# A change to a kernel

A Trainium2 kernel in Tile. Each change is traced through the code before it is run; then its result is given, and at the end why.

## The inputs

From the reference program:

~~~python
D_MODEL = 1024
BATCH = 1
SEQ = 512
DEPTH = 2
N_A = DEPTH // 2
N_B = DEPTH - N_A
POOL_WINDOWS = (2, 4, 8, 16)
POOL_GROUPS = len(POOL_WINDOWS)
GC = D_MODEL // POOL_GROUPS
N_HEADS = 16
HEAD_DIM = D_MODEL // N_HEADS
D_FF = 4 * D_MODEL
Q_BLOCK = 128
EPS = 1e-6
kernel_name = "yoco_pool_stickbreak_trunk"
_drawn_inputs = setup_inputs
def setup_inputs(seed: int = 0) -> dict:
    key = jax.random.key(seed)
    ks = jax.random.split(key, 16)
    D, HD = D_MODEL, N_HEADS * HEAD_DIM
    nrm = lambda k, shape, fan_in: jax.random.normal(k, shape, jnp.float32) * (fan_in ** -0.5)
    gain = lambda k, shape: 1.0 + 0.05 * jax.random.normal(k, shape, jnp.float32)
    return {
        "x": jax.random.normal(ks[0], (BATCH, SEQ, D), jnp.float32),
        "pool_w": nrm(ks[1], (N_A, POOL_GROUPS, GC, GC), GC),
        "pool_scale": 0.5 + jax.random.uniform(ks[2], (N_A, D), jnp.float32),
        "w_q": nrm(ks[3], (N_B, D, HD), D),
        "w_kv": nrm(ks[4], (D, 2 * HD), D),
        "kv_norm_g": gain(ks[5], (D,)),
        "w_o": nrm(ks[6], (N_B, HD, D), HD),
        "w_up": nrm(ks[7], (DEPTH, D, D_FF), D),
        "w_down": nrm(ks[8], (DEPTH, D_FF, D), D_FF),
        "mix_pre_g": gain(ks[9], (DEPTH, D)),
        "mix_post_g": gain(ks[10], (DEPTH, D)),
        "mlp_pre_g": gain(ks[11], (DEPTH, D)),
        "mlp_post_g": gain(ks[12], (DEPTH, D)),
    }
def setup_inputs(seed=0):
    import zlib
    import numpy as np
    out = dict(_drawn_inputs(seed))
    spreads = {}
    factors = {}
    for name, (base, spread) in spreads.items():
        noise = np.random.default_rng([zlib.crc32(name.encode()), seed]).standard_normal(out[name].shape)
        drawn = base * np.exp(spread * noise) if base else spread * noise
        out[name] = __import__('jax').numpy.asarray(drawn.astype(out[name].dtype))
    for name, factor in factors.items():
        out[name] = (out[name] * factor).astype(out[name].dtype)
    return out
~~~

## The kernel

This version passes the check below.

~~~python
from contextlib import ExitStack, nullcontext
from functools import partial
import numpy as np
import concourse.bass as bass
import concourse.tile as tile
from concourse import mybir
from concourse._compat import with_exitstack
F32 = mybir.dt.float32
F32R = mybir.dt.float32r
ACT = mybir.ActivationFunctionType
ALU = mybir.AluOpType
P = 128
D = 1024
S = 512
T = S // P
KC = D // P
FF = 4096
NJ = FF // P
GRP = 4
GROUPS = (2, 3, 3, 3, 3)
MOST = max(GROUPS)
HEADS = 16
HD = 64
PAIRS = HEADS // 2
WINDOWS = (2, 4, 8, 16)
EPS = 1e-6
TINY = 1e-24
TS = [slice(t * P, (t + 1) * P) for t in range(T)]
NS = [slice(0, 512), slice(512, 1024)]
SEG = {3: (0, 512), 2: (512, 384), 1: (896, 256), 0: (1152, 128)}
NSEG = 1280
MIX_ORDER = [
    (w[0], [int(w[1:])] if w[0] == "z" else [int(c) for c in w[1:]])
    for w in """z13 q00 q01 v0 r1 b0 q1 z3 p02 p00 v1 c02 e1 r0 c00 p01 b1 e0 p12 w0 c01 p10 c12 p11 c10 w1 m00 q2
    m01 c11 v2 s00 f10 f11 b2 q3 p21 g00 p22 s01 v3 g01 m11 c22 V0 b3 c21 f21 m10 a00 i0 g11 s11 k0 p32
    s10 p31 g10 m21 c32 c31 V1 a01 S00 f31 a11 p20 S01 a10 p30 S11 W0 m31 g21 S10 n00 c20 W1 c30 t00 f20
    n01 m20 s31 n10 h00 n11 i1 t01 l00 t11 s20 t10 f30 g31 m30 h10 k1 h01 h11 l01 s30 l10 s21 l11 i2 V3
    z6 u0 V2 g30 i3 a31 a21 S31 a30 S21 u1 g20 S30 a20 W3 S20 k2 n30 u2 W2 n31 n21 n20 t21 k3 t31 h21
    t30 h31 t20 l21 u3 h30 l31 h20 l30 l20""".split()
]
ATT_ORDER = [
    (w[0], int(w[1]), [int(c) for c in w[2:]])
    for w in """V001 K0 V02 P0 V03 S0 P1 T0 V101 S1 A0 P2 T1 V123 A1 S2 P3 T2 O00123 A2 S3 P4 V201 T3 A3
    S4 P5 T4 V223 S5 A4 P6 V301 T5 S6 A5 V323 P7 T6 E1""".split()
]
END_ORDER = [
    (w if w.startswith("d7") else w.rstrip("0123456789"), [int(c) for c in w if c.isdigit() and not w.startswith("d7")])
    for w in """D6 R0 R1 z1 z0 x01 z2 x00 x02 y02 sc0 A60 y01 y00 x11 oc60 A61 y11 x10 od60 E01 y10
    mu0 oc61 x12 E00 y12 od61 sc1 T00 hh6 T02 T01 ah00 O00 ah02 d7h ah01 O01 hl6 al02 F01 mu1 E11 ov01
    T11 al00 T10 ah11 al01 F11 ah10 al11 T12 A70 al10 ah12 d7l al12 ov00 A71 oc70 od70 O10 oc71 od71 F00
    ov10 hh7 O11 hl7 G01 ov11 G00 ev01 G11 ev00 s01 E10 ev11 s00 g01 s11 F10 V0 g00 G10 a01 O20 a00 S01
    ev10 S00 O21 ov20 s10 W0 g11 O30 V1 ov21 n01 g10 n00 t01 a11 t00 h01 O31 ov30 a10 S11 E20 ov31 i1
    l01 F20 S10 k1 G20 i0 W1 E21 ev20 R3 n11 k0 s20 F21 t11 h00 g20 G21 R2 E31 h11 l00 ev21 F31 n10 l11
    s21 t10 G31 h10 g21 V2 E30 ev31 a20 s31 F30 l10 S20 G30 a21 i2 u0 ev30 S21 k2 s30 W2 g31 V3 n20 g30
    u1 n21 a31 i3 a30 S31 k3 t20 S30 t21 h20 u2 W3 n31 l20 n30 h21 t31 t30 h31 l21 u3 h30 l31 l30""".split()
]
R_SCALE, R_MIX_POST0, R_MLP_PRE0, R_MLP_POST0, R_MIX_POST1, R_MLP_POST1 = range(6)
C_MIX_PRE0, C_KV, C_MIX_PRE1, C_MLP_PRE1 = range(4)
@with_exitstack
def trunk(ctx, tc, x, consts, grow, pw, wup, wdn, wq, wk, wv, wo, out):
    nc = tc.nc
    pool = lambda name, bufs=1, **kw: ctx.enter_context(tc.tile_pool(name=name, bufs=bufs, **kw))
    keep = pool("keep")
    work = pool("work")
    wts = pool("wts")
    psum = pool("psum", 8, space=bass.MemoryType.PSUM)
    dram = pool("dram", space=bass.MemoryType.DRAM)
    nc.scalar.preload_act_table_set("sigmoid_and_others")
    uid = [0]
    def name(s):
        uid[0] += 1
        return f"{s}{uid[0]}"
    def ps():
        return psum.tile([P, 512], F32, tag="ps", name=name("ps"))
    xt = [keep.tile([P, D], F32, tag=f"x{t}", name=f"x{t}") for t in range(T)]
    eye = keep.tile([P, P + 4 * KC], F32, tag="eye", name="eye")
    ident, gc = eye[:, :P], eye[:, P:]
    for n in NS:
        nc.sync.dma_start(xt[0][:, n], x[TS[0], n])
    mhalf = keep.tile([P, 1], F32, tag="mhalf", name="mhalf")
    nc.vector.memset(mhalf, -0.5)
    xn3 = work.tile([P, 3, D], F32, tag="xn3", name="xn3")
    turn = [0]
    def xn_tile():
        turn[0] += 1
        return xn3[:, turn[0] % 3]
    def spare_tile():
        return work.tile([P, D], F32, tag="spare", name=name("spare"))
    def gain_row(r, t=None):
        t = work.tile([P, D], F32, tag="grow", name=name("grow")) if t is None else t
        nc.sync.dma_start(t, grow[r : r + 1, :].broadcast_to((P, D)))
        return t
    behind, latest = {}, {}
    def weight(src, tiles, scaled=None):
        raw = wts.tile([P, D], F32, tag="raw", bufs=2, name=name("raw"))
        nc.sync.dma_start(raw, src)
        def later(engine):
            return tc.issue_after(behind[engine].ins) if engine in behind else nullcontext()
        if scaled is not None:
            with later("pool"):
                scaled(raw)
        hi, lo = tiles
        with later("act"):
            nc.scalar.copy(hi, raw)
        with later("dve"):
            nc.vector.tensor_tensor(out=lo, in0=raw, in1=hi.bitcast(F32), op=ALU.subtract)
        return hi, lo
    def gains(lo, n):
        def scaled(raw):
            for k in range(n):
                c = raw[:, k * D // n : (k + 1) * D // n]
                nc.scalar.mul(c, c, gc[:, lo + k : lo + k + 1])
        return scaled
    gate, queue, made, ahead, dn_pool, att_pool = [False], [], {}, 4, [None], [None]
    def want(key, src, scaled=None):
        queue.append((key, src, scaled))
    def place(k):
        if k[0] == "dn":
            return dn_pool[0].pop(0)
        if k == ("o", 6):
            both = att_pool[0].tile([P, 2, D], F32R, tag="v", bufs=2, name=name("w"))
        else:
            count[0] += 1
            fourth = k[0] in "vkqo" and count[0] % 4 == 0 or k[0] == "up" and k[2] == 1
            both = wts.tile([P, 2, D], F32R, tag="wx" if fourth else "w", bufs=1 if fourth else 3, name=name("w"))
        return [both[:, 0], both[:, 1]]
    apart, kept, going = [], {}, []
    def split_apart(mp):
        if going and going[0] is not None and going[0][1] == 3:
            k, _, raw, hi, _ = going.pop(0)
            kept[k] = dram.tile([2, P, D], F32, tag=f"kept{len(kept)}", name=name("kept"))
            for n, t in enumerate((hi.bitcast(F32), raw)):
                latest["sp"] = nc.sync.dma_start(kept[k][n], t)
        if apart:
            k, src, scaled = apart.pop(0)
            n = len(apart) % 5
            if n < 3:
                raw = mp.tile([P, D], F32, tag="apart", bufs=3, name=name("apart"))
            else:
                raw = spare_tile() if n == 3 else work.tile([P, D], F32, tag="grow", name=name("apart"))
            with tc.issue_after(latest["sp"].ins) if "sp" in latest else nullcontext():
                nc.sync.dma_start(raw, src)
            going.append([k, 0, raw, None, scaled])
        for x in going:
            k, n, raw, hi, scaled = x
            if n == 1:
                if scaled is not None:
                    scaled(raw)
            elif n == 2:
                hi = x[3] = apart_hi[0][:, len(kept) % 2]
                nc.scalar.copy(hi, raw)
                nc.vector.tensor_tensor(out=raw, in0=raw, in1=hi.bitcast(F32), op=ALU.subtract)
            x[1] += 1
    count, apart_hi = [0], [None]
    def make():
        k, src, scaled = queue.pop(0)
        if k in kept:
            made[k] = place(k)
            for n, t in enumerate(made[k]):
                latest["sp"] = nc.sync.dma_start(t.bitcast(F32), kept[k][n])
            return
        made[k] = weight(src, place(k), scaled)
    def fill(n=1):
        if gate[0]:
            behind.update(latest)
        for _ in range(n):
            if queue and len(made) < ahead and (queue[0][0][0] != "dn" or dn_pool[0]):
                make()
    def get(key):
        while key not in made:
            make()
        return made.pop(key)
    for l in range(2):
        if l == 1:
            n = len(queue)
            for what, i, part in ATT_ORDER:
                if what == "V" and 0 in part:
                    for h in range(2):
                        want(("v", i, h), wv[i, h], gains(C_KV * KC + 4 * h, 4))
                elif what == "P":
                    want(("k", i), wk[i], gains(C_KV * KC, KC))
                    want(("q", i), wq[i], gains(C_MIX_PRE1 * KC, KC))
                elif what == "O" or what == "E":
                    for c in range(2 * i, 2 * i + 2 if what == "O" else PAIRS):
                        want(("o", c), wo[c])
            apart.extend(x for x in queue[n:] if x[0] not in [("o", c) for c in range(2)])
            queue[n - GRP : n + GRP] = queue[n : n + GRP] + queue[n - GRP : n]
        for j in range(NJ):
            want(("up", l, j), wup[l, j])
        for j in range(NJ - GRP, NJ):
            want(("dn", l, j), wdn[l, j])
    def split(src, hi, lo):
        latest["act"] = nc.scalar.copy(hi, src)
        latest["dve"] = nc.vector.tensor_tensor(out=lo, in0=src, in1=hi.bitcast(F32), op=ALU.subtract)
    def square_sum(src, junk, st, col):
        latest["act"] = nc.scalar.activation(junk, src, ACT.Square, scale=D**-0.5, accum_out=st[:, col : col + 1])
    def total(st, col, eps, op=ALU.add):
        nc.gpsimd.tensor_scalar(
            out=st[:, col + 2 : col + 3], in0=st[:, col : col + 1], scalar1=st[:, col + 1 : col + 2],
            scalar2=eps, op0=ALU.add, op1=op,
        )
    def power(st, col):
        r = st[:, col + 3 : col + 4]
        latest["pool"] = nc.gpsimd.tensor_tensor(out=r, in0=st[:, col + 2 : col + 3], in1=mhalf, op=ALU.pow)
        return r
    def mm3(dst, ah, al, bh, bl, start, stop):
        nc.tensor.matmul(dst, ah, bh, start=start, stop=False)
        nc.tensor.matmul(dst, ah, bl, start=False, stop=False)
        nc.tensor.matmul(dst, al, bh, start=False, stop=stop)
    xnh = keep.tile([P, KC, S], F32R, tag="xnh", name="xnh")
    xnl = keep.tile([P, KC, S], F32R, tag="xnl", name="xnl")
    mlp_eps, normed_by, early = {}, {}, []
    class Update:
        def __init__(self, t, gpost, scaled, eps=EPS, gpre=None, final=False, xn=None, gcol=None):
            self.t, self.gpost, self.scaled, self.eps = t, gpost, scaled, eps
            self.gpre, self.gcol, self.final = gpre, gcol, final
            self.xn = xn_tile() if xn is None else xn
            self.st = keep.tile([P, 8], F32, tag=f"stat{t}", bufs=4, name=name("stat"))
            self.cuts = NS
            if final and t == T - 1:
                self.cuts, self.scaled = [NS[0], slice(512, 768), slice(768, 1024)], xn_tile()
        def squares_of(self, n, y):
            square_sum(y, self.xn[:, self.cuts[n]], self.st, (0, 1, 4)[n])
            if n == 1 and len(self.cuts) > 2:
                total(self.st, 0, self.eps)
        def product(self, n, y):
            cut = self.cuts[n]
            nc.vector.tensor_tensor(out=self.scaled[:, cut], in0=y, in1=self.gpost[:, cut], op=ALU.mult)
        def square(self, n, y):
            self.squares_of(n, y)
            self.product(n, y)
        def first_rstd(self):
            if len(self.cuts) == 2:
                total(self.st, 0, self.eps)
            else:
                both = self.st[:, 2:3]
                nc.gpsimd.tensor_tensor(out=both, in0=both, in1=self.st[:, 4:5], op=ALU.add)
            self.r = power(self.st, 0)
        def add_part(self, n):
            x, cut = xt[self.t], self.cuts[n]
            latest["dve"] = nc.vector.scalar_tensor_tensor(
                out=x[:, cut], in0=self.scaled[:, cut], scalar=self.r, in1=x[:, cut], op0=ALU.mult, op1=ALU.add
            )
        def squares_of_x(self, n):
            cut = self.cuts[n]
            square_sum(xt[self.t][:, cut], self.xn[:, cut], self.st, 4 + n)
        def add(self):
            self.first_rstd()
            for n, cut in enumerate(self.cuts):
                self.add_part(n)
                if self.final:
                    nc.sync.dma_start(out[TS[self.t], cut], xt[self.t][:, cut])
                else:
                    self.squares_of_x(n)
        def rstd(self):
            normed_by[self.t] = self
            if self.gpre is None and self.gcol is None:
                total(self.st, 4, EPS)
            else:
                total(self.st, 4, TINY, ALU.max)
            self.r = power(self.st, 4)
        def homogeneous_eps(self):
            m, q, r = self.st[:, 6:7], self.st[:, 0:1], self.r
            e = mlp_eps[self.t] = keep.tile([P, 1], F32, tag=f"eps{self.t}", bufs=2, name=name("eps"))
            nc.vector.tensor_scalar(out=q, in0=m, scalar1=EPS, scalar2=r, op0=ALU.add, op1=ALU.mult)
            nc.vector.tensor_scalar(out=q, in0=q, scalar1=r, scalar2=None, op0=ALU.mult)
            nc.vector.scalar_tensor_tensor(out=e, in0=q, scalar=EPS, in1=q, op0=ALU.mult, op1=ALU.mult)
        def norm_part(self, n):
            src, dst = xt[self.t][:, n], self.xn[:, n]
            if self.gpre is None:
                latest["act"] = nc.scalar.mul(dst, src, self.r)
            else:
                latest["dve"] = nc.vector.scalar_tensor_tensor(
                    out=dst, in0=src, scalar=self.r, in1=self.gpre[:, n], op0=ALU.mult, op1=ALU.mult
                )
        def norm(self):
            for n in NS:
                self.norm_part(n)
        def transposes(self, h):
            pt = ps()
            for c in range(4):
                k = 4 * h + c
                nc.tensor.transpose(pt[:, TS[c]], self.xn[:, k * P : (k + 1) * P], ident)
            return pt
        def parts(self, h, pt):
            ks = slice(4 * h, 4 * h + 4)
            return pt.rearrange("p (k c) -> p k c", k=4), xnh[:, ks, TS[self.t]], xnl[:, ks, TS[self.t]]
        def high(self, h, pt):
            v, hi, lo = self.parts(h, pt)
            if self.gcol is None:
                latest["act"] = nc.scalar.copy(hi, v)
                return
            for c in range(4):
                k = self.gcol + 4 * h + c
                latest["act"] = nc.scalar.mul(hi[:, c], v[:, c], gc[:, k : k + 1])
        def low(self, h, pt):
            v, hi, lo = self.parts(h, pt)
            if self.gcol is None:
                latest["dve"] = nc.vector.tensor_tensor(out=lo, in0=v, in1=hi.bitcast(F32), op=ALU.subtract)
                return
            for c in range(4):
                k = self.gcol + 4 * h + c
                latest["dve"] = nc.vector.scalar_tensor_tensor(
                    out=lo[:, c], in0=v[:, c], scalar=gc[:, k : k + 1], in1=hi[:, c].bitcast(F32),
                    op0=ALU.mult, op1=ALU.subtract,
                )
        def transpose(self):
            for h in range(2):
                pt = self.transposes(h)
                self.high(h, pt)
                self.low(h, pt)
    pending = {}
    def need(*tiles):
        for t in tiles:
            if t in pending:
                pending.pop(t).transpose()
    def contract(lhs, w, y, first, update=None, tiles=range(T), soon=False):
        last = len(lhs) - 1
        ups = {}
        for t in tiles:
            up = ups[t] = update(t, y[t]) if update is not None else None
            cuts = up.cuts if up is not None else NS
            pds = [ps()[:, : cut.stop - cut.start] for cut in cuts]
            def product(n, cs):
                for c in cs:
                    (lh, ll), (wh, wl) = lhs[c], w[c]
                    mm3(
                        pds[n], lh[:, TS[t]], ll[:, TS[t]], wh[:, cuts[n]], wl[:, cuts[n]],
                        c == 0, c == last,
                    )
            def evacuate(n):
                part = y[t][:, cuts[n]]
                if first:
                    nc.scalar.copy(part, pds[n])
                else:
                    nc.vector.tensor_tensor(out=part, in0=pds[n], in1=part, op=ALU.add)
                if up is not None:
                    up.square(n, part)
            normed = up is not None and not up.final
            if t == 0:
                product(0, range(last))
                product(1, range(last))
                product(0, [last])
            else:
                product(0, range(last + 1))
            if normed and t == T - 1 and not soon:
                ups[0].transpose()
            evacuate(0)
            if normed and t > 0:
                ups[t - 1].rstd()
                ups[t - 1].norm()
            if t == 0:
                product(1, [last])
            elif normed and t == T - 1:
                product(1, [0])
                ups[1].transpose()
                product(1, range(1, last + 1))
            else:
                product(1, range(last + 1))
                if normed and soon and t == 2:
                    ups[0].transpose()
            evacuate(1)
            for n in range(2, len(cuts)):
                product(n, range(last + 1))
                evacuate(n)
            if up is None:
                fill()
            else:
                up.add()
                if normed and t == T - 2:
                    behind.update(latest)
        if normed:
            ups[T - 1].rstd()
            ups[T - 1].norm()
            for t in (T - 2, T - 1):
                pending[t] = ups[t]
    def y_tiles():
        return [work.tile([P, D], F32, tag=f"y{t}", name=name(f"y{t}")) for t in range(T)]
    class Seven:
        PRODUCTS = (
            (0, "r11", "w11", 0, 0), (1, "s3", "t3", 1, 1), (0, "s2", "t2", 1, 0), (1, "r22", "t4", 1, 0),
            (0, "s1", "t1", 1, 1), (2, "r12", "w21", 0, 0), (0, "s4", "w22", 0, 1),
        )
        def __init__(self, l, first, n, mp):
            self.l, self.first, self.n, self.mp = l, first, n, mp
            self.banks, self.written, self.operands = {}, None, {}
        def load(self, second):
            n = self.n
            if second:
                w = self.w2 = xn3
            else:
                w = self.w1 = self.mp.tile([P, MOST, D], F32, tag="w1", name=name("w1"))
            src = wdn[self.l, self.first : self.first + 2 * n].rearrange("(n k) p d -> k p n d", k=2)
            nc.sync.dma_start(w[:, :n], src[1 if second else 0])
        def squares(self):
            self.r = self.mp.tile([P, 2, MOST, S], F32, tag="r", bufs=2, name=name("r"))
        def part(self, b):
            return self.r[:, b % 2, b // 2]
        def left(self, i):
            n, key = self.n, self.PRODUCTS[i][1]
            lo, hi = slice(0, S // 2), slice(S // 2, S)
            r11, r21, r12, r22 = (self.r[:, k, :n, h] for k in range(2) for h in (lo, hi))
            if i == 0:
                self.s1 = self.mp.tile([P, MOST, S // 2], F32, tag="s1", name=name("s1"))
            s1 = self.s1[:, :n]
            sub = lambda out, x, y, op=ALU.subtract: nc.vector.tensor_tensor(out=out, in0=x, in1=y, op=op)
            if key == "s3":
                sub(s1, r21, r22, ALU.add)
                sub(r21, r11, r21)
                sub(r11, s1, r11)
            elif key == "r22":
                sub(r11, r12, r11)
            src = {"r11": r11, "s3": r21, "s2": r11, "r22": r22, "s1": s1, "r12": r12, "s4": r11}[key]
            a = self.mp.tile([P, 2, MOST, S // 2], F32R, tag="a", bufs=2, name=name("a"))
            split(src, a[:, 0, :n], a[:, 1, :n])
            return a
        def right(self, i):
            n, key = self.n, self.PRODUCTS[i][2]
            w11, w12, w21, w22 = (w[:, :n, h] for w in (self.w1, self.w2) for h in NS)
            if i == 0:
                self.e = self.mp.tile([P, MOST, 512], F32, tag="e", name=name("e"))
            e = self.e[:, :n]
            combine = lambda out, x, y, op=ALU.subtract: nc.vector.tensor_tensor(out=out, in0=x, in1=y, op=op)
            if key == "t3":
                combine(e, w22, w12)
            elif key == "t2":
                combine(e, e, w11, ALU.add)
            elif key == "t4":
                combine(e, w21, e)
            elif key == "t1":
                combine(w12, w12, w11)
            src = {"w11": w11, "t3": e, "t2": e, "t4": e, "t1": w12, "w21": w21, "w22": w22}[key]
            w = self.mp.tile([P, 2, MOST, 512], F32R, tag="w", bufs=2, name=name("w"))
            split(src, w[:, 0, :n], w[:, 1, :n])
            return w
        def make(self, i):
            self.operands[i] = self.left(i), self.right(i)
        def product(self, i, y, first):
            a, w = self.operands.pop(i)
            at, _, _, tokens, half = self.PRODUCTS[i]
            start = at not in self.banks
            if start:
                self.banks[at] = [ps(), ps()]
            for t, bank in enumerate(self.banks[at]):
                for q in range(self.n):
                    for k, (x, z) in enumerate(((0, 0), (0, 1), (1, 0))):
                        nc.tensor.matmul(
                            bank, a[:, x, q, TS[t]], w[:, z, q], start=start and q == 0 and k == 0,
                            stop=q == self.n - 1 and k == 2, skip_group_check=True,
                        )
                part = y[2 * tokens + t][:, NS[half]]
                if first and (tokens, half, t) not in first:
                    nc.scalar.copy(part, bank)
                    first.add((tokens, half, t))
                else:
                    nc.vector.tensor_tensor(out=part, in0=bank, in1=part, op=ALU.add)
    def mlp(l, mp, update):
        gate[0] = False
        y = y_tiles()
        firsts = [2 * sum(GROUPS[:g]) for g in range(len(GROUPS))]
        plain = 2 * sum(GROUPS)
        groups = [Seven(l, firsts[g], n, mp) for g, n in enumerate(GROUPS)]
        steps = [n for n in range(1, 34)] if l == 0 else []
        squares = []
        written = {None}
        def up(j, pu=None):
            if pu is None:
                pu = ps()
                up_block(pu, get(("up", l, j)), slice(0, S))
            if j < plain:
                g = max(g for g, f in enumerate(firsts) if f <= j)
                r = groups[g].part(j - firsts[g])
            else:
                r = mp.tile([P, S], F32, tag="rp", name=name("rp"))
            nc.scalar.activation(r, pu, ACT.Relu)
            nc.scalar.activation(r, r, ACT.Square)
            if j >= plain:
                if j < plain + 3:
                    if j == plain:
                        squares.append(mp.tile([P, 3, 2, S], F32R, tag="r", bufs=2, name=name("sq")))
                    a = squares[0][:, j - plain]
                else:
                    a = work.tile([P, 2, S], F32R, tag="spare", name=name("sq"))
                split(r, a[:, 0], a[:, 1])
                squares.append((a[:, 0], a[:, 1]))
        entering = dict(normed_by)
        groups[0].load(0)
        groups[0].squares()
        if l == 0:
            apart_hi[0] = wts.tile([P, 2, D], F32R, tag="wx", name=name("wx"))
        need(0, 1)
        n0 = 2 * GROUPS[0]
        first = early[:]
        while len(first) < n0:
            first.append((ps(), get(("up", l, len(first)))))
        for j, (pu, w) in enumerate(first):
            if j == n0 - 1:
                need(2, 3)
                groups[0].load(1)
            if j >= len(early):
                up_block(pu, w, slice(0, S // 2))
        early.clear()
        for j, (pu, w) in enumerate(first):
            up_block(pu, w, slice(S // 2, S))
            up(j, pu)
            fill()
        with tc.issue_after(latest["act"].ins), tc.issue_after(latest["dve"].ins):
            for i in range(2):
                groups[0].make(i)
        for g, group in enumerate(groups):
            coming = groups[g + 1] if g + 1 < len(groups) else None
            if coming:
                coming.squares()
            ups = list(range(firsts[g + 1], firsts[g + 1] + 2 * GROUPS[g + 1]) if coming else range(plain, NJ))
            if g == 0:
                up(ups.pop(0))
                fill()
            else:
                with tc.issue_after(latest["dve"].ins):
                    while entering:
                        entering.popitem()[1].homogeneous_eps()
            for i in range(7):
                group.product(i, y, written if g == 0 else None)
                if 7 * g + i in steps:
                    with tc.issue_after(latest["act"].ins), tc.issue_after(latest["dve"].ins):
                        split_apart(mp)
                if ups:
                    up(ups.pop(0))
                if i + 2 < 7:
                    group.make(i + 2)
                    if i + 2 == 4 and coming:
                        coming.load(0)
                    if i + 2 == 6 and coming:
                        coming.load(1)
                elif coming:
                    coming.make(i + 2 - 7)
                elif i == 5:
                    piece = lambda tag, k, bufs=1: mp.tile([P, k, D], F32R, tag=tag, bufs=bufs, name=name("dn"))
                    w, e, x = piece("w1", 3), piece("e", 1), piece("w", 3, 2)
                    c, d = (piece("apart", 1, 3)[:, 0] for _ in range(2))
                    dn_pool[0] = [[w[:, 0], w[:, 1]], [w[:, 2], e[:, 0]], [c, d], [x[:, 0], x[:, 1]]]
                if l == 0:
                    behind.update(latest)
                fill()
        assert not apart and not going
        gpost = gain_row((R_MLP_POST0, R_MLP_POST1)[l])
        count[0] = 0
        w = [get(("dn", l, j)) for j in range(plain, NJ)]
        dn_pool[0] = None
        fill(ahead)
        with tc.manual_schedule(engines={mybir.EngineType.PE}):
            contract(squares[1:], w, y, False, lambda t, y: update(t, y, gpost))
    def up_block(pu, w, cols):
        wh = w[0].rearrange("p (k c) -> p k c", k=KC)
        wl = w[1].rearrange("p (k c) -> p k c", k=KC)
        for k in range(KC):
            nc.tensor.matmul(pu[:, cols], wh[:, k, :], xnh[:, k, cols], start=k == 0, stop=False)
            nc.tensor.matmul(pu[:, cols], wh[:, k, :], xnl[:, k, cols], start=False, stop=False)
            nc.tensor.matmul(pu[:, cols], wl[:, k, :], xnh[:, k, cols], start=False, stop=k == KC - 1)
    with tc.tile_pool(name="mix0", bufs=1, reuse_waits="tile") as mp:
        warm = mp.tile([P, 512], mybir.dt.bfloat16, tag="warm", name="warm")
        nc.gpsimd.memset(warm, 0.0)
        BW = P + max(WINDOWS)
        bands = [mp.tile([P, 4 * BW], F32, tag=f"band{i}", name=f"band{i}") for i in range(2)]
        row = mp.tile([P, D], F32, tag="row", name="row")
        nc.vector.memset(row, 0.0)
        ones = mp.tile([P, P], F32, tag="ones", name="ones")
        nc.gpsimd.memset(ones, 1.0)
        nc.sync.dma_start(row[:1], grow[R_SCALE : R_SCALE + 1, :])
        at = P + 4 * KC
        nc.sync.dma_start(bands[0], consts[:, at : at + 4 * BW])
        nc.sync.dma_start(xt[1], x[TS[1], :])
        nc.sync.dma_start(eye, consts[:, :at])
        wpool = [mp.tile([P, D], F32, tag=f"pw{i}", name=f"pw{i}") for i in range(2)]
        nc.sync.dma_start(wpool[0], pw[0])
        nc.sync.dma_start(bands[1], consts[:, at + 4 * BW :])
        nc.sync.dma_start(wpool[1], pw[1])
        nc.sync.dma_start(xt[2], x[TS[2], :])
        nc.sync.dma_start(xt[3], x[TS[3], :])
        gpost = gain_row(R_MIX_POST0)
        gpre0 = gain_row(R_MLP_PRE0, spare_tile())
        scale = mp.tile([P, D], F32, tag="scale", name="scale")
        junk = mp.tile([P, D], F32, tag="junk", name="junk")
        pwarm = ps()
        left, stats, ups, ys, own = {}, {}, {}, {}, {}
        BLOCKS = [range(0, 3), range(3, 6), range(6, 8)]
        def busy(n):
            for _ in range(n):
                nc.tensor.matmul(pwarm, warm[:, :P], warm, start=True, stop=True)
        def scale_row(n):
            left["r", n] = ps()
            nc.tensor.matmul(left["r", n], ones, row[:, NS[n]], start=True, stop=True)
        def scale_copy(n):
            nc.scalar.copy(scale[:, NS[n]], left.pop(("r", n)))
        def linear(i):
            for b in range(4):
                k, g = C_MIX_PRE0 * KC + 4 * i + b, 2 * i + b // 2
                w = wpool[i][:, b * 256 : (b + 1) * 256]
                nc.vector.scalar_tensor_tensor(
                    out=w, in0=w, scalar=gc[:, k : k + 1], in1=scale[:, g * 256 : (g + 1) * 256],
                    op0=ALU.mult, op1=ALU.mult,
                )
        def first_squares(t, n=None):
            if t not in stats:
                stats[t] = keep.tile([P, 8], F32, tag=f"stat{t}", bufs=4, name=name("stat"))
            if n is None:
                nc.vector.memset(stats[t][:, 1:2], 0.0)
                square_sum(xt[t], junk, stats[t], 0)
            else:
                square_sum(xt[t][:, NS[n]], junk[:, NS[n]], stats[t], n)
        def first_norm(t):
            total(stats[t], 0, EPS)
            left["v", t] = power(stats[t], 0)
        def band(t):
            own[t] = mp.tile([P, 4 * BW], F32, tag=f"own{t}", name=f"own{t}")
            nc.vector.tensor_scalar(
                out=own[t], in0=bands[min(t, 1)], scalar1=left.pop(("v", t)), scalar2=None, op0=ALU.mult
            )
        def pooled(t, i):
            left["p", t, i] = ps()
            for c, cb in enumerate(BLOCKS[i]):
                g = cb // 2
                nc.tensor.matmul(
                    left["p", t, i][:, c * BW : (c + 1) * BW], xt[t][:, cb * P : (cb + 1) * P],
                    own[t][:, g * BW : (g + 1) * BW], start=True, stop=True,
                )
        def copied(t, i):
            if t not in ys:
                ys[t] = mp.tile([P, KC, BW], F32, tag=f"y{t}", name=f"y{t}")
            b = BLOCKS[i]
            n = len(b) * BW
            nc.scalar.copy(
                ys[t][:, b[0] : b[-1] + 1].rearrange("p k c -> p (k c)"), left.pop(("p", t, i))[:, :n]
            )
        def reached(t, h):
            b = slice(4 * h, 4 * h + 4)
            first = ys[t][:, b, : max(WINDOWS)]
            nc.vector.tensor_tensor(out=first, in0=first, in1=ys[t - 1][:, b, P:], op=ALU.add)
        def mixed(t, h):
            if t not in ups:
                xn = mp.tile([P, D], F32, tag="xn", name="xn") if t == T - 1 else None
                ups[t] = Update(t, gpost, mp.tile([P, D], F32, tag=f"m{t}", name=f"m{t}"), gpre=gpre0, xn=xn)
            pm = left["m", t, h] = ps()
            for g in (2 * h, 2 * h + 1):
                o = pm[:, (g % 2) * 256 : (g % 2) * 256 + 256]
                for k in range(2):
                    ws = slice(((g % 2) * 2 + k) * 256, ((g % 2) * 2 + k) * 256 + 256)
                    nc.tensor.matmul(o, ys[t][:, 2 * g + k, :P], wpool[h][:, ws], start=k == 0, stop=k == 1)
        def transposes(t, h):
            left["t", t, h] = ups[t].transposes(h)
        def load_up(j):
            k, src, _ = queue.pop(0)
            assert k == ("up", 0, j)
            if j < 2:
                raw = wts.tile([P, D], F32, tag="raw", bufs=2, name=name("raw"))
            else:
                raw = mp.tile([P, D], F32, tag=f"raw{j}", name=name("raw"))
            nc.sync.dma_start(raw, src)
            left["L", j] = raw, place(k)
        def high_up(j):
            raw, (hi, lo) = left["L", j]
            latest["act"] = nc.scalar.copy(hi, raw)
        def low_up(j):
            raw, (hi, lo) = left["L", j]
            latest["dve"] = nc.vector.tensor_tensor(out=lo, in0=raw, in1=hi.bitcast(F32), op=ALU.subtract)
        def half_up(j):
            early.append((ps(), left.pop(("L", j))[1]))
            up_block(*early[j], slice(0, S // 2))
        steps = {
            "z": busy, "r": scale_row, "e": scale_copy, "w": linear, "q": first_squares, "v": first_norm,
            "b": band, "p": pooled, "c": copied, "f": reached, "m": mixed,
            "s": lambda t, h: ups[t].squares_of(h, left["m", t, h]),
            "g": lambda t, h: ups[t].product(h, left["m", t, h]),
            "V": lambda t: ups[t].first_rstd(), "a": lambda t, h: ups[t].add_part(h),
            "S": lambda t, h: ups[t].squares_of_x(h), "W": lambda t: ups[t].rstd(),
            "n": lambda t, h: ups[t].norm_part(NS[h]), "t": transposes,
            "h": lambda t, h: ups[t].high(h, left["t", t, h]), "l": lambda t, h: ups[t].low(h, left["t", t, h]),
            "i": high_up, "k": low_up, "u": half_up,
        }
        for j in range(GRP):
            load_up(j)
        on = mybir.EngineType
        with tc.manual_schedule(engines={on.PE, on.Activation, on.DVE, on.Pool}):
            for step, which in MIX_ORDER:
                steps[step](*which)
    with tc.tile_pool(name="mlp0", bufs=1, reuse_waits="tile") as mp:
        mlp(0, mp, lambda t, y, gpost: Update(t, gpost, y, mlp_eps[t]))
    with tc.tile_pool(name="att", bufs=1, reuse_waits="tile") as ap:
        att_pool[0] = ap
        def values(u, part):
            if u not in vs:
                w = [get(("v", u, h)) for h in range(2)]
                vs[u] = w, ap.tile([P, T, 4, 2, HD], F32R, tag="v", bufs=2, name=name("v"))
            w, v = vs[u]
            for s in part:
                need(s)
                pv = ps()
                for k in range(KC):
                    c = slice((k % 4) * 256, (k % 4) * 256 + 256)
                    mm3(
                        pv[:, :256], xnh[:, k, TS[s]], xnl[:, k, TS[s]],
                        w[k // 4][0][:, c], w[k // 4][1][:, c], k == 0, k == KC - 1,
                    )
                pv4 = pv[:, :256].rearrange("p (h d) -> p h d", h=4)
                nc.scalar.copy(v[:, s, :, 0, :], pv4)
                nc.vector.tensor_tensor(
                    out=v[:, s, :, 1, :], in0=pv4, in1=v[:, s, :, 0, :].bitcast(F32), op=ALU.subtract
                )
        started = {}
        def start(key):
            need(0, 1)
            started[key] = ps(), get(key)
            up_block(*started[key], slice(0, S // 2))
        def project(key):
            need(*range(T))
            if key in started:
                pq, w = started.pop(key)
                up_block(pq, w, slice(S // 2, S))
            else:
                pq = ps()
                up_block(pq, get(key), slice(0, S))
            return pq
        def qk_tile(tag):
            return ap.tile([P, S], F32R, tag=tag, name=name(tag))
        half = [slice(0, HD), slice(HD, P)]
        def queries_keys(p):
            both = []
            for what in "kq":
                src = project((what, p))
                hi, lo = qk_tile(f"{what}h"), qk_tile(f"{what}l")
                latest["act"] = nc.scalar.copy(hi, src)
                latest["dve"] = nc.vector.tensor_tensor(out=lo, in0=src, in1=hi.bitcast(F32), op=ALU.subtract)
                both.append((hi, lo))
                fill()
            return both
        begin = ap.tile([P, NSEG], mybir.dt.bfloat16, tag="begin", name="begin")
        nc.gpsimd.memset(begin, 0.0)
        us = [ap.tile([P, NSEG + 1], F32, tag=f"u{a}", name=f"u{a}") for a in range(2)]
        for lo, n in SEG.values():
            c = min(n - P, 1)
            d = begin[:, lo + n - P - c : lo + n]
            nc.gpsimd.affine_select(
                out=d, in_=d, pattern=[[-1, P + c]], base=c - 1, channel_multiplier=1,
                compare_op=ALU.not_equal, fill=1.0,
            )
        for at in [lo for lo, n in SEG.values()] + [NSEG]:
            for u in us:
                nc.gpsimd.memset(u[:, at : at + 1], 0.0)
        class Head:
            SCORES = (((3,), 0), ((2,), 512), ((1, 0), 896))
            TURNS = ((0,), (1, 3), (2,))
            def __init__(self, qk, p, a):
                self.qk, self.p, self.a, self.u = qk, p, a, us[a]
                self.pz, self.pt, self.parts, self.to = {}, {}, {}, {}
            def against(self, b):
                tiles, at = self.SCORES[b]
                o = 0
                for i in tiles:
                    n = SEG[i][1]
                    nc.scalar.activation(
                        self.u[:, at + o + 1 : at + o + n], self.pz[b][:, o + 1 : o + n], ACT.Sigmoid, scale=-0.125
                    )
                    o += n
            def for_(self, b):
                if b not in self.to:
                    if not self.to:
                        self.w = ap.tile([P, NSEG], F32, tag="w", bufs=2, name=name("w"))
                    self.to[b] = True
                tiles, at = self.SCORES[b]
                n = sum(SEG[i][1] for i in tiles)
                nc.scalar.activation(self.w[:, at : at + n], self.pz[b][:, :n], ACT.Sigmoid, scale=0.125)
            def scan(self):
                self.e = ap.tile([P, NSEG], F32, tag="e", name=name("e"))
                nc.vector.tensor_tensor_scan(
                    out=self.e[:, ::-1], data0=self.u[:, 1:][:, ::-1], data1=begin[:, ::-1],
                    initial=0.0, op0=ALU.mult, op1=ALU.max,
                )
            def weigh(self):
                nc.vector.tensor_tensor(out=self.w, in0=self.w, in1=self.e, op=ALU.mult)
            def turn(self, b):
                pt = ps()
                c = 0
                n = sum(T - s for s in self.TURNS[b]) * P
                hi, lo = (
                    ap.tile([P, n], F32R, tag=f"{x}{n}", bufs=4 if n == S else 2, name=name(x)) for x in ("ah", "al")
                )
                for s in self.TURNS[b]:
                    self.parts[s] = hi, lo, c
                    for i in range(s, T):
                        at = SEG[i][0] + s * P
                        nc.tensor.transpose(pt[:, c : c + P], self.w[:, at : at + P], ident)
                        c += P
                self.pt[b] = pt[:, :n], hi, lo
            def high(self, b):
                src, hi, lo = self.pt[b]
                latest["act"] = nc.scalar.copy(hi, src)
            def low(self, b):
                src, hi, lo = self.pt[b]
                latest["dve"] = nc.vector.tensor_tensor(out=lo, in0=src, in1=hi.bitcast(F32), op=ALU.subtract)
            def products(self, v):
                po = self.po = ps()
                for s in range(T):
                    c = self.parts[s][2]
                    for n in range(2):
                        nc.tensor.matmul(
                            po[:, s * P :], v[:, s, (2 * self.p + self.a) % 4].rearrange("p a d -> p (a d)"),
                            self.parts[s][n][:, c : c + S - s * P],
                            start=n == 0 and s == 0, stop=n == 1 and s == T - 1,
                        )
            def out_low(self, o):
                nc.scalar.copy(o[half[self.a], :], self.po[half[1], :])
            def out(self, o):
                own = half[self.a]
                nc.vector.tensor_tensor(out=o[own, :], in0=self.po[half[0], :], in1=o[own, :], op=ALU.add)
        def scores(hs, b):
            (kh, kl), (qh, ql) = hs[0].qk
            for x in hs:
                x.pz[b] = ps()
            o = 0
            for i in Head.SCORES[b][0]:
                n = SEG[i][1]
                for m, (x, y) in enumerate(((qh, kh), (qh, kl), (ql, kh))):
                    for h in hs:
                        own = half[h.a]
                        nc.tensor.matmul(
                            h.pz[b][:, o : o + n], x[own, TS[i]], y[own, :n], start=m == 0, stop=m == 2,
                        )
                o += n
        def weights(p):
            hs = [Head(qk[p], p, a) for a in range(2)]
            for b in range(3):
                scores(hs, b)
            for x in hs:
                for b in range(3):
                    x.against(b)
                    x.for_(b)
                x.scan()
                x.weigh()
            return hs
        def transposed(hs):
            for x in hs:
                for b in range(3):
                    x.turn(b)
                    x.high(b)
                    x.low(b)
        def pair_tile(p):
            if p < PAIRS - 1:
                both = ap.tile([P, D], F32R, tag="ohl", bufs=5, name=name("ohl"))
            else:
                both = ap.tile([P, NSEG], F32R, tag="e", name=name("ohl"))[:, :D]
            return both[:, NS[0]], both[:, NS[1]]
        def o_tile():
            return ap.tile([P, S], F32, tag="o", name=name("o"))
        def mix_pair(p, v):
            o = o_tile()
            for x in heads[p]:
                x.products(v)
                x.out_low(o)
                x.out(o)
            os[p] = pair_tile(p)
            split(o, *os[p])
        vs, os, wos, y = {}, {}, {}, y_tiles()
        def out_proj(u, tiles):
            if u not in wos:
                wos[u] = [get(("o", 2 * u + c)) for c in range(2)]
            contract([os[2 * u + c] for c in range(2)], wos[u], y, u == 0, None, tiles)
        def end():
            p, last = PAIRS - 2, PAIRS - 1
            heads[last] = [Head(qk[last], last, a) for a in range(2)]
            w = {c: get(("o", c)) for c in range(2, 6)}
            bank, o, ups, up = {}, {}, {}, {}
            def projected(key, t, n, pairs, first, stop):
                if first:
                    bank[key, t, n] = ps()
                dst = bank[key, t, n]
                for c in pairs:
                    (lh, ll), (wh, wl) = os[c], w[c]
                    mm3(
                        dst, lh[:, TS[t]], ll[:, TS[t]], wh[:, NS[n]], wl[:, NS[n]],
                        first and c == pairs[0], stop and c == pairs[-1],
                    )
            def added(key, t, n):
                part = y[t][:, NS[n]]
                nc.vector.tensor_tensor(out=part, in0=bank.pop((key, t, n)), in1=part, op=ALU.add)
            def update(t):
                if t not in ups:
                    ups[t] = Update(t, gpost1, y[t], gcol=C_MLP_PRE1 * KC)
                return ups[t]
            def products(q, a):
                heads[q][a].products(vs[q // 2][1])
            def out_low(q, a):
                if q not in o:
                    o[q] = o_tile()
                heads[q][a].out_low(o[q])
            def high(q):
                os[q] = pair_tile(q)
                latest["act"] = nc.scalar.copy(os[q][0], o[q])
            def low(q):
                latest["dve"] = nc.vector.tensor_tensor(
                    out=os[q][1], in0=o[q], in1=os[q][0].bitcast(F32), op=ALU.subtract
                )
            def transposes(t, h):
                bank["t", t, h] = ups[t].transposes(h)
            def taken(*key):
                return queue.pop([k for k, _, _ in queue].index(key))
            def load_out(c, parts):
                if c not in w:
                    taken("o", c)
                    w[c] = [None, None] if c == 7 else place(("o", c))
                for n in parts:
                    if c == 7:
                        w[c][n] = ap.tile([P, NSEG], F32R, tag="w", bufs=2, name=name("w"))[:, :D]
                    nc.sync.dma_start(w[c][n].bitcast(F32), kept["o", c][n])
            def load_up(j):
                src = taken("up", 1, j)[1]
                up[j] = wts.tile([P, D], F32, tag="raw", bufs=2, name=name("raw"))
                nc.sync.dma_start(up[j], src)
            def high_up(j):
                up[j] = up[j], place(("up", 1, j))
                latest["act"] = nc.scalar.copy(up[j][1][0], up[j][0])
            def low_up(j):
                raw, (hi, lo) = up[j]
                latest["dve"] = nc.vector.tensor_tensor(out=lo, in0=raw, in1=hi.bitcast(F32), op=ALU.subtract)
            def half_up(j):
                early.append((ps(), up[j][1]))
                up_block(*early[j], slice(0, S // 2))
            last_heads = heads[last]
            steps = {
                "z": lambda b: scores(last_heads, b), "x": lambda a, b: last_heads[a].against(b),
                "y": lambda a, b: last_heads[a].for_(b), "sc": lambda a: last_heads[a].scan(),
                "mu": lambda a: last_heads[a].weigh(), "T": lambda a, b: last_heads[a].turn(b),
                "ah": lambda a, b: last_heads[a].high(b), "al": lambda a, b: last_heads[a].low(b),
                "A": products, "oc": out_low, "od": lambda q, a: heads[q][a].out(o[q]), "hh": high, "hl": low,
                "O": lambda t, n: projected("O", t, n, (2, 3), True, True), "ov": lambda t, n: added("O", t, n),
                "E": lambda t, n: projected("E", t, n, (4, 5), True, False),
                "F": lambda t, n: projected("E", t, n, (6,), False, False),
                "G": lambda t, n: projected("E", t, n, (7,), False, True), "ev": lambda t, n: added("E", t, n),
                "s": lambda t, n: update(t).squares_of(n, y[t][:, NS[n]]),
                "g": lambda t, n: ups[t].product(n, y[t][:, NS[n]]),
                "V": lambda t: ups[t].first_rstd(), "a": lambda t, n: ups[t].add_part(n),
                "S": lambda t, n: ups[t].squares_of_x(n), "W": lambda t: ups[t].rstd(),
                "n": lambda t, n: ups[t].norm_part(NS[n]), "t": transposes,
                "h": lambda t, n: ups[t].high(n, bank["t", t, n]), "l": lambda t, n: ups[t].low(n, bank["t", t, n]),
                "D": lambda c: load_out(c, range(2)), "d7h": lambda: load_out(7, [0]),
                "d7l": lambda: load_out(7, [1]), "R": load_up, "i": high_up, "k": low_up, "u": half_up,
            }
            on = mybir.EngineType
            with tc.manual_schedule(engines={on.PE, on.Activation, on.DVE, on.Pool, on.SP}):
                for step, which in END_ORDER:
                    steps[step](*which)
        def until(key):
            while key not in made:
                make()
        qk, heads = {}, {}
        for what, i, part in ATT_ORDER:
            if what == "V":
                values(i, part)
            elif what == "K":
                start(("k", i))
            elif what == "P":
                qk[i] = queries_keys(i)
                if i == PAIRS - 1:
                    until(("o", 5))
            elif what == "S":
                gate[0] = True
                heads[i] = weights(i)
                fill()
            elif what == "T":
                transposed(heads[i])
                behind.update(latest)
            elif what == "A":
                mix_pair(i, vs[i // 2][1])
            elif what == "O" and part:
                out_proj(i, part)
                if i == 0:
                    with tc.issue_after(latest["sp"].ins):
                        gpost1 = gain_row(R_MIX_POST1)
            elif what == "E":
                end()
    with tc.tile_pool(name="mlp1", bufs=1, reuse_waits="tile") as mp:
        mlp(1, mp, lambda t, y, gpost: Update(t, gpost, y, mlp_eps[t], final=True))
def constants(gains):
    s, t = np.arange(P)[:, None], np.arange(P)[None, :]
    eye = (s == t).astype(np.float32)
    first, later = [], []
    for w in WINDOWS:
        inside = ((s <= t) & (s > t - w)).astype(np.float32)
        before = ((s - P > t - w).astype(np.float32) / np.float32(w))[:, : max(WINDOWS)]
        first.extend((inside / np.minimum(t + 1, w).astype(np.float32) - eye, before))
        later.extend((inside / np.float32(w) - eye, before))
    return np.concatenate([eye, gains, *first, *later], axis=1).astype(np.float32)
def kernel(x, pool_w, pool_scale, w_q, w_kv, kv_norm_g, w_o, w_up, w_down,
           mix_pre_g, mix_post_g, mlp_pre_g, mlp_post_g):
    import concourse.bacc as bacc
    from concourse.bass_utils import run_bass_kernel_spmd
    a = {k: np.asarray(v) for k, v in locals().items() if not k.startswith(("bacc", "run"))}
    col = lambda g: g.reshape(KC, P).T
    blocks = lambda w, n: w.reshape(KC, P, -1, n).transpose(2, 1, 0, 3)
    wv = blocks(a["w_kv"][:, D:], 256).reshape(4, P, 2, D).transpose(0, 2, 1, 3)
    arrays = {
        "x": a["x"][0],
        "consts": constants(
            np.concatenate([col(a["mix_pre_g"][0]), col(a["kv_norm_g"]), col(a["mix_pre_g"][1]),
             col(a["mlp_pre_g"][1])], 1)
        ),
        "grow": np.stack([
            a["pool_scale"][0], a["mix_post_g"][0], a["mlp_pre_g"][0], a["mlp_post_g"][0],
            a["mix_post_g"][1], a["mlp_post_g"][1],
        ]),
        "pw": a["pool_w"][0].reshape(2, 4, P, 256).transpose(0, 2, 1, 3).reshape(2, P, D),
        "wup": np.stack([blocks(w, P).reshape(NJ, P, D) for w in a["w_up"]]),
        "wdn": a["w_down"].reshape(2, NJ, P, D),
        "wq": blocks(a["w_q"][0], P).reshape(PAIRS, P, D),
        "wk": blocks(a["w_kv"][:, :D], P).reshape(PAIRS, P, D),
        "wv": wv,
        "wo": a["w_o"][0].reshape(PAIRS, P, D),
    }
    nc = bacc.Bacc("TRN2", target_bir_lowering=False, num_devices=1, dynamic_dma_scratch_size=256)
    given, args = {}, []
    for key, v in arrays.items():
        v = np.ascontiguousarray(v)
        given[f"in_{key}"] = v
        args.append(nc.dram_tensor(f"in_{key}", v.shape, mybir.dt.from_np(v.dtype), kind="ExternalInput").ap())
    args.append(nc.dram_tensor("out_0", (S, D), F32, kind="ExternalOutput").ap())
    with tile.TileContext(nc, schedule_with_timeline_sim=True) as tc:
        trunk(tc, *args)
    r = run_bass_kernel_spmd(nc, [given], core_ids=[0])
    return np.asarray(r.results[0]["out_0"]).reshape(1, S, D)
~~~

## The check

Each version is built for the chip and then run in the instruction-level simulator with its race detector on. The run must end, and the outputs must be finite and agree with the reference within bounds. A version can fail by a data race, a semaphore race, a deadlock, NaN or inf, wrong values, a read of memory that it has not written, or a refusal by the build. The simulator fills memory that was never written with NaN and refuses most reads of bytes that still belong to an earlier tile. Tile gives a tile its slot at its first write; tiles of one tag take their slots in the order in which the code first writes them, while other ready work may be reordered; a deadlock over slots is found when the kernel is built.

## Change 1, to the kernel above

~~~diff
--- before.py
+++ after.py
@@ -40,8 +40,8 @@
 ]
 ATT_ORDER = [
     (w[0], int(w[1]), [int(c) for c in w[2:]])
-    for w in """V001 K0 V02 P0 V03 S0 P1 T0 V101 S1 A0 P2 T1 V123 A1 S2 P3 T2 O00123 A2 S3 P4 V201 T3 A3
-    S4 P5 T4 V223 S5 A4 P6 V301 T5 S6 A5 V323 P7 T6 E1""".split()
+    for w in """V001 K0 V02 P0 V03 S0 P1 V10 T0 V11 S1 A0 P2 T1 V12 A1 S2 P3 V13 T2 O00123 A2 S3 P4 V201 T3 A3
+    S4 P5 V22 T4 V23 S5 A4 P6 V301 T5 S6 A5 V323 P7 T6 E1""".split()
 ]
 END_ORDER = [
     (w if w.startswith("d7") else w.rstrip("0123456789"), [int(c) for c in w if c.isdigit() and not w.startswith("d7")])
@@ -833,9 +833,13 @@
             for x in hs:
                 for b in range(3):
                     x.against(b)
+            hs[0].scan()
+            for x in hs:
+                for b in range(3):
                     x.for_(b)
-                x.scan()
-                x.weigh()
+            hs[0].weigh()
+            hs[1].scan()
+            hs[1].weigh()
             return hs
         def transposed(hs):
             for x in hs:
~~~

### Trace

1. Hunks in order.
   - `ATT_ORDER`: `V101` becomes `V10` before `T0` and `V11` after it. `V123` becomes `V12` in place and `V13` after `P3`. `V223` becomes `V22` before `T4` and `V23` after it. This touches the value weights (tags `w`, `wx`), value tiles (tag `v`) and PSUM tag `ps`.
   - `weights(p)`: all `against` calls come first, then `hs[0].scan()`, all `for_`, `hs[0].weigh()`, `hs[1].scan()`, `hs[1].weigh()`. This touches `pz` banks, `us`, `w` (2 bufs) and `e` (1 buf) of the attention pool.

2. Parsing and queue. `V10` gives `("V", 1, [0])`, and `if what == "V" and 0 in part` queues `v10`, `v11` once. `V11`, `V12`, `V13`, `V22`, `V23` queue nothing. `V10` still lies between `P1` and `P2`, so the queue is unchanged: v00 v01 k0 q0 | k1 q1 v10 v11 k2 q2 k3 q3 o0 o1 k4 q4 v20 v21 k5 q5 k6 q6. Closed: no key is lost or doubled.

3. `weights(p)`: does the single `e` slot come under pressure? `hs[0].scan()` writes e0 from `us[0]`, which all three `against` calls of head 0 fill. `hs[0].weigh()` is e0's only reader and precedes `hs[1].scan()` in code. e1 waits for e0's release, which needs only head 0's `for_` products. Those need no e1. No cycle.

4. `w` of the attention pool: head 0's and head 1's are first written in `for_`, in that order. The earlier pair's two tiles are read by `turn` in `T`, and `T(i-1)` precedes `S(i)` in every case (`T0` before `S1`, `T2` before `S3`, `T4` before `S5`). Six `pz` banks live until `for_`; two of the eight banks remain, and neither `against`, `scan` nor `for_` asks for a bank. Every element is written before `weigh`. This hunk closes.

5. Value weights now live longer. Which slots do they hold? `place` counts and sends every fourth to the single slot: `tag="wx" if fourth else "w", bufs=1 if fourth else 3`. The 32 up tiles of layer 0, four of them placed before `mlp(0)`, bring `count` to 32. `fill` keeps four made, so v00, v01, k0, q0 become 33 to 36 (q0 in `wx`). Then `count[0] = 0`; `dn` returns before counting. From there:
   - k1 1 `w`, q1 2 `w`, v10 3 `w`, v11 4 `wx`
   - k2 5 `w`, q2 6 `w`, k3 7 `w`, q3 8 `wx`
   
   If the first four were instead made after the reset, the residues mod 4 would be the same.

6. Does q3 need v11's slot? Both are tag `wx`, one buffer, with no tile between them. q3's first write (the DMA from `kept` into `t.bitcast(F32)`) can start only after every reader of v11 is done. Readers of v11 are the k = 4..7 products in `values(1, ...)`: `w[k // 4][0][:, c], w[k // 4][1][:, c]`. With the change the last such call is `V13`, placed after `P3`.

7. Can `V13` run before q3 arrives? `P3` calls `queries_keys(3)`, whose second projection does `pq = ps()` and then `up_block(pq, get(key), slice(0, S))`; its first matmul, which is pq's first write, reads q3. `V13` then does `pv = ps()` and writes it by `mm3`. Both are tag `ps`. Tiles of a tag are first written in code order, so pv cannot get its slot ahead of pq. The chain is: q3 load waits for v11's release, v11's release waits for `V13`'s matmuls, pv waits for pq's first write, pq's first write waits for q3. It is a closed cycle.

8. Could reordering or early filling break it? `fill` may create q3 earlier in code, but the slot still waits for all v11 accessors. Eight PSUM banks do not help, because the tie is the first-write order. `need(3)` is already satisfied and adds nothing. In the old order `V123` stood before `P3`, so v11's last read and its pv tiles came before q3's pq; that tie did not exist.

9. Remaining moves. `V10` before `T0`: v10 (`w`) and v11 (`wx`, after q0, whose reader is `P0`) are available, and value tile 1 is the second of two `v` buffers. Closed. For u = 2: v20 is 13, v21 14, k5 15, q5 16 (`wx`, after q4 at 12). k6 at 17 is a `w` and is needed at `P6`, after `V23`. `V22` and `V23` both precede `P6`. At `P5`, k5 takes the third `w` slot and q5 takes `wx`. Closed.

10. Weighing: the second hunk and the `V10` and `V22` moves hold. `V13` behind `P3` makes a slot cycle through `wx` and the `ps` order, independent of schedule timing. The forecast is that the build finds a deadlock before any value is computed.

Verdict before the run: it deadlocks (chance of passing: 4 in 100).

### Result

The version deadlocked.

~~~text
DeadlockException: Deadlock detected!
Tile w446_3765 (needed by I-3766, InstDMACopy from kernel.py::160) is waiting for a slot of tag 'wx' of pool 'wts' (bufs=1); all of that tag's slots are held by w398_3483.
Tile w490_3991 (needed by I-3992, InstDMACopy from kernel.py::160) is waiting for a slot of tag 'w' of pool 'wts' (bufs=3); all of that tag's slots are held by w394_3451, w480_3923, w485_3957.
If the tiles on a line above must be live at the same time, raise bufs= for their tag or give some of them another tag.
  line 1029, in kernel: with tile.TileContext(nc, schedule_with_timeline_sim=True) as tc:
~~~

## Trying a fix

Steps 6 and 7 found it. By the recount, w446 is likely q3, waiting for `wx` held by w398, v11. The second line follows: w394 is likely v10, also held for `V13`, with o0 and o1 (w480, w485) blocking k4 (w490). `V13` must precede `P3`.

~~~diff
--- before.py
+++ after.py
@@ -41,5 +41,5 @@
 ATT_ORDER = [
     (w[0], int(w[1]), [int(c) for c in w[2:]])
-    for w in """V001 K0 V02 P0 V03 S0 P1 V10 T0 V11 S1 A0 P2 T1 V12 A1 S2 P3 V13 T2 O00123 A2 S3 P4 V201 T3 A3
+    for w in """V001 K0 V02 P0 V03 S0 P1 V10 T0 V11 S1 A0 P2 T1 V12 A1 S2 V13 P3 T2 O00123 A2 S3 P4 V201 T3 A3
     S4 P5 V22 T4 V23 S5 A4 P6 V301 T5 S6 A5 V323 P7 T6 E1""".split()
 ]
~~~

With `V13` between `S2` and `P3`, the last reads of v10 and v11 need only tiles written earlier, so q3 gets `wx` and pq follows pv. The new tie puts pv behind the six score banks of `S2`, which `for_` releases after `T1` has freed `w`. Value tile 1 is complete before `A2`. The queue and counts stay as they were; `V22` and `V23` still precede `P6`. A hidden fault in the reordered `weights` is the remaining risk. Chance of passing: 91 in 100.

The patched version passed the check.

The run confirms that the build completes with `V13` ahead of `P3`; it tested no hunk alone, and the patched version was not run on a chip. The patch cures the fault for the check. It gives up only `V13`'s place behind `P3`. "`V13` must precede `P3`" holds while v11 and q3 share the one `wx` buffer and `ps()` keeps one tag: a second buffer for every tile of tag `wx`, not only in `place`, is another place to mend, its space untested.

## Why change 1 failed

The deciding rule is that tiles of one tag are first written in code order, so a PSUM tile written from a weight that still waits for its slot holds back every later tile of tag `ps`. A later product therefore cannot be the one that frees that slot. The cycle comes from the single `wx` buffer in `place` and the one tag in `ps()`.

On a chip. The build stops while the instructions are being ordered, so no program exists and nothing reaches a chip.

The trace in hindsight. The forecast was right. Steps 5 to 7 decided it, and they hold.

Step 6 followed only v11. `V13` also reads v10 for k = 0 to 3, and v10 holds one of the three `w` slots. That block follows from the `wx` cycle: k4 is read only in `P4`, behind `V13`, so v10 would be released in time if `V13` could run.

The pass of the patched version, which keeps the `weights` hunk and the `V10`, `V11`, `V12`, `V22` and `V23` placements, agrees with steps 3, 4 and 9 for these parts together. It does not test any of them alone. Step 8's claim that reordering and spare PSUM banks do not help agrees with the deadlock.

To carry over. When a step that reads a long-held weight is moved later, number the weight tiles through their slot tags, and check whether a load needed by an earlier-written step of a shared PSUM tag waits for the slot that the moved step must release.
